# A change to a kernel

A Trainium2 kernel in raw Bass for eight cores. Each change is traced through the code before it is run; then its result is given, and at the end why.

## The inputs

From the reference program:

~~~python
D_MODEL = 1024
BATCH = 1
SEQ = 1024
DEPTH = 1
HEAD_DIM = 64
N_Q_HEADS = 8
N_KV_HEADS = 2
Q_PER_KV = N_Q_HEADS // N_KV_HEADS
ATTN_WIDTH = N_Q_HEADS * HEAD_DIM
KV_WIDTH = N_KV_HEADS * HEAD_DIM
WINDOW = 128
BLOCK = 128
ROPE_THETA = 500000.0
ROT_DIM = HEAD_DIM // 4
POOL_WINDOWS = (2, 4, 8, 16)
N_POOL_GROUPS = len(POOL_WINDOWS)
POOL_WIDTH = D_MODEL - ATTN_WIDTH
POOL_GROUP_WIDTH = POOL_WIDTH // N_POOL_GROUPS
MIX_WIDTH = ATTN_WIDTH + POOL_WIDTH
IN_PROJ_WIDTH = ATTN_WIDTH + 2 * KV_WIDTH + POOL_WIDTH
D_FF = 2816
FFN_RESIDUAL_WEIGHT = 0.5
LN_EPS = 1e-5
DEEPNORM_ALPHA = (2.0 * DEPTH) ** 0.25
DEEPNORM_BETA = (8.0 * DEPTH) ** -0.25
N_SUBLAYERS = 3
ADA_WIDTH = 3 * N_SUBLAYERS * D_MODEL
NEG_INF = -1e30
kernel_name = "hymba_swa_sink_multiscale_pool_macaron_deepnorm_adaln"
_drawn_inputs = setup_inputs
def setup_inputs(seed: int = 0) -> dict:
    key = jax.random.key(seed)
    ks = jax.random.split(key, 24)
    L, D = DEPTH, D_MODEL
    def nrm(k, shape, scale):
        return jax.random.normal(k, shape, jnp.float32) * scale
    v_cols = jnp.ones((IN_PROJ_WIDTH,), jnp.float32).at[
        ATTN_WIDTH + KV_WIDTH:ATTN_WIDTH + 2 * KV_WIDTH].set(DEEPNORM_BETA)
    return {
        "x": nrm(ks[0], (BATCH, SEQ, D), 1.0),
        "c": nrm(ks[1], (BATCH, D), 1.0),
        "w_ada": nrm(ks[2], (L, D, ADA_WIDTH), 0.1 * D ** -0.5),
        "b_ada": nrm(ks[3], (L, ADA_WIDTH), 0.01),
        "ffn1_w1": nrm(ks[4], (L, D, D_FF), D ** -0.5),
        "ffn1_w3": nrm(ks[5], (L, D, D_FF), D ** -0.5),
        "ffn1_w2": nrm(ks[6], (L, D_FF, D), DEEPNORM_BETA * D_FF ** -0.5),
        "ln1_g": 1.0 + nrm(ks[7], (L, D), 0.05),
        "ln1_b": nrm(ks[8], (L, D), 0.05),
        "w_in": nrm(ks[9], (L, D, IN_PROJ_WIDTH), D ** -0.5) * v_cols,
        "b_in": nrm(ks[10], (L, IN_PROJ_WIDTH), 0.01),
        "attn_sinks": nrm(ks[11], (L, N_Q_HEADS), 0.5),
        "w_pool": nrm(ks[12], (L, N_POOL_GROUPS, POOL_GROUP_WIDTH, POOL_GROUP_WIDTH), POOL_GROUP_WIDTH ** -0.5),
        "pool_scale": 1.0 + nrm(ks[13], (L, POOL_WIDTH), 0.1),
        "w_out": nrm(ks[14], (L, MIX_WIDTH, D), DEEPNORM_BETA * MIX_WIDTH ** -0.5),
        "b_out": nrm(ks[15], (L, D), 0.01),
        "ln2_g": 1.0 + nrm(ks[16], (L, D), 0.05),
        "ln2_b": nrm(ks[17], (L, D), 0.05),
        "ffn2_w1": nrm(ks[18], (L, D, D_FF), D ** -0.5),
        "ffn2_w3": nrm(ks[19], (L, D, D_FF), D ** -0.5),
        "ffn2_w2": nrm(ks[20], (L, D_FF, D), DEEPNORM_BETA * D_FF ** -0.5),
        "ln3_g": 1.0 + nrm(ks[21], (L, D), 0.05),
        "ln3_b": nrm(ks[22], (L, D), 0.05),
    }
def setup_inputs(seed=0):
    import zlib
    import numpy as np
    out = dict(_drawn_inputs(seed))
    spreads = {}
    factors = {'b_ada': 8.0, 'b_in': 21.408, 'attn_sinks': 30.059, 'b_out': 7.036}
    for name, (base, spread) in spreads.items():
        noise = np.random.default_rng([zlib.crc32(name.encode()), seed]).standard_normal(out[name].shape)
        drawn = base * np.exp(spread * noise) if base else spread * noise
        out[name] = __import__('jax').numpy.asarray(drawn.astype(out[name].dtype))
    for name, factor in factors.items():
        out[name] = (out[name] * factor).astype(out[name].dtype)
    return out
~~~

## The kernel

This version passes the check below. Parts that the changes do not touch are left out, as marked.

~~~python
import concourse.bass as bass
from concourse import mybir
from contextlib import ExitStack
NCORES = 8
P = 128
D = 1024
S = 1024
KC = D // P
H = 512
FF = 2816
BLOCKS = FF // (2 * P)
HEAD = 64
NH = 8
PER_KV = 4
IN_W = 1280
WIN = (2, 4, 8, 16)
ALPHA = 2.0 ** 0.25
EPS = 1e-5
PREV, OWN = 0, 1
ZA, ZB, ZC = BLOCKS, BLOCKS + 1, BLOCKS + 2
G0 = BLOCKS + 3
PANELS = G0 + BLOCKS
Z_COLS = {ZA: (0, 512), ZB: (512, 512), ZC: (1024, 256)}
Z_K, Z_V, Z_Q = 0, 128, 512
Z_POOL = (256, 384, 1024, 1152)
Z_PREV_W = 768
GATINGS = [(b, tile) for b in range(BLOCKS - 2) for tile in (PREV, OWN)]
GATINGS += [(b, tile) for tile in (PREV, OWN) for b in (BLOCKS - 2, BLOCKS - 1)]
E2 = len(GATINGS)
FIRST = 2
FRONT = 2 * FIRST
BUSY = range(FIRST, BLOCKS - 2)
GROUPS = H // P
EARLY = 4
SH1, SC1, GT1, SH2, SC2, GT2, SH3, SC3, GT3 = range(9)
LATE = (GT1, SH2, SC2, GT2, SH3, SC3, GT3)
GATES = (GT1, GT2, GT3)
PIECES = EARLY + 2 * len(LATE)
def unit_half(a):
    return LATE[(a - EARLY) // 2], (a - EARLY) % 2
def pieces_of(unit):
    return EARLY + 2 * (LATE.index(unit) + 1)
ADA_AHEAD = {2: (4,), 3: (5,), 4: (6, 7), 5: (8,), 6: (9,), 7: (10, 11), 8: (12,)}
SUMS_IN = {2: 4, 3: 6, 4: 6, 5: 6, 6: 6, 7: 4, 8: 4}
ADA_LAST, ADA_MIX, ADA_END = 13, (14, 15), (16, 17)
def sums_in(b):
    before, through = (sum(n for x, n in SUMS_IN.items() if x < b + y) for y in (0, 1))
    return [(EARLY + n // GROUPS, n % GROUPS) for n in range(before, through)], range(EARLY + before // GROUPS, EARLY + through // GROUPS)
SPREAD_AT = {11: (0, 0), 12: (0, 1)}
def stream():
    order = [("ada", 0), ("ada", 1), ("ada", 2), ("ada", 3), ("w", 0), ("w", 1), ("w2", 0), ("w", 2), ("w2", 1), ("w", 3)]
    for b in range(2, BLOCKS - 1):
        order += [("ada", a) for a in ADA_AHEAD.get(b, ())]
        order += [("w2", b)] + [("w", b + 2)] * (b + 2 < BLOCKS)
    order += [("ada", ADA_LAST), ("w2", BLOCKS - 1), ("w", ZA), ("w", ZB), ("w", ZC)] + [("ada", a) for a in ADA_MIX]
    order += [("wo", 0), ("wo", 1)] + [("w", w) for w in range(G0, G0 + 3)] + [("w2", BLOCKS), ("w2", BLOCKS + 1)]
    order += [("w", G0 + b) for b in range(3, 6)]
    for b in range(2, BLOCKS):
        order += [("w2", BLOCKS + b)] + ([("w", G0 + b + 4)] if b + 4 < BLOCKS else [])
        if b in ADA_END_AT:
            order.append(("ada", ADA_END[ADA_END_AT.index(b)]))
    return order
ADA_END_AT = (3, 6)
ADA_SUMS = ((4, 5), (7, 8))
RAW, HIGH = 6, 2
ORDER = stream()
STREAM = [what for what in ORDER if what[0] != "w2"]
PLACE = {what: n for n, what in enumerate(STREAM)}
QUARTERED = 6
V_BADA, V_G1, V_B1, V_G2, V_B2, V_BOUT, V_PS = 0, 72, 80, 88, 96, 104, 112
NV = 116
T_ID, T_OWN, T_OWN_T, T_PREV_T, T_ROPE, T_FLAG, T_NEG = 0, 128, 256, 384, 512, 576, 577
NT = 578
U1, U2P, U2O, U3 = 0, 8, 12, 16
def above(eng, sem, n):
    if n > 0:
        eng.wait_ge(sem, n)
def layer(nc, t, o_out):
    f32, f32r, u32 = mybir.dt.float32, mybir.dt.float32r, mybir.dt.uint32
    ALU, ACT, AX = mybir.AluOpType, mybir.ActivationFunctionType, mybir.AxisListType
    cur = [(nc.sbuf_base + 31) // 32 * 32]
    def at(name, shape, dtype, offset=None):
        size = 4
        for x in shape[1:]:
            size *= x
        if offset is None:
            offset = cur[0]
            cur[0] += (size + 31) // 32 * 32
        return nc.alloc_sbuf_tensor_at(name, shape, dtype, offset=offset)
    raw_at = cur[0]
    raw = [at(f"raw{s}", [P, KC, H], f32) for s in range(RAW)]
    piece = [at(f"piece{s}", [P, GROUPS, D], f32, raw_at + s * KC * H * 4) for s in range(RAW)]
    low = [at(f"low{s}", [P, KC, H], f32r, raw_at + s * KC * H * 4) for s in range(RAW)]
    high = [at(f"high{s}", [P, KC, H], f32r) for s in range(HIGH)]
    mixed = at("mixed", [P, KC, P], f32, cur[0])
    u_hi = at("u_hi", [P, 2, KC, P], f32r)
    u_lo = at("u_lo", [P, 2, KC, P], f32r)
    h = [at(f"h{i}", [P, D], f32) for i in range(2)]
    tmp = at("tmp", [P, D], f32)
    turned = tmp.rearrange("p (k n) -> p k n", n=P)
    gate = at("gate", [P, D], f32)
    c_row = at("c_row", [P, D], f32)
    c_one = tmp[0:1, :]
    g3_row, b3_row = (piece[(len(STREAM) - RAW) % RAW][:, i] for i in range(2))
    gated = at("gated", [P, 2, 2 * P], f32)
    gt_hi = [at(f"gt_hi{i}", [P, 2, P], f32r) for i in range(2)]
    gt_lo = [at(f"gt_lo{i}", [P, 2, P], f32r) for i in range(2)]
    tables = at("tables", [P, NT], f32)
    vec = at("vec", [P, NV], f32)
    ones = at("ones", [P, P], f32)
    mods = at("mods", [P, 9 * KC], f32)
    coef = at("coef", [P, 3, 2, KC], f32)
    keep = at("keep", [P, 2, 2, KC], f32)
    sinks = at("sinks", [P, 2 * NH], f32)
    stats = at("stats", [P, 18], f32)
    small = at("small", [P, 8 + 2 * 28 + KC], f32)
    warm = small[:, 5:6]
    mean_var, var_eps, half_pow, rstd = small[:, 0:2], small[:, 2:3], small[:, 3:4], small[:, 4:5]
    row_max, neg_max, sink_sh, sink_exp, row_sum, denom, recip = (
        [small[:, 8 + 28 * kv + 4 * i:12 + 28 * kv + 4 * i] for kv in range(2)] for i in range(7))
    neg_sinks = sinks[:, NH:]
    over = cur[0]
    w2_raw = [at(f"w2_raw{s}", [P, 2, D], f32) for s in range(2)]
    w2_lo = [at(f"w2_lo{s}", [P, 2, D], f32r, over + s * 2 * D * 4) for s in range(2)]
    w2_hi = [at(f"w2_hi{s}", [P, 2, D], f32r) for s in range(2)]
    end = cur[0]
    cur[0] = over
    z_own = at("z_own", [P, IN_W], f32)
    z_prev = at("z_prev", [P, Z_PREV_W], f32)
    q_t = at("q_t", [P, PER_KV, P], f32)
    k_t = at("k_t", [P, 2, P], f32)
    probs = at("probs", [P, 2, PER_KV, P], f32)
    pt = at("pt", [P, 2, PER_KV, P], f32)
    diff_t = at("diff_t", [P, 4, P], f32)
    b_in = at("b_in", [P, IN_W], f32)
    window = at("window", [P, 2, 4, P], f32)
    w_pool = at("w_pool", [P, 4, P], f32)
    cur[0] = max(cur[0], end)
    assert cur[0] <= nc.sbuf_usable_end, (cur[0], nc.sbuf_usable_end)
    ident = tables[:, T_ID:T_ID + P]
    z = (z_prev, z_own)
    ctx = ExitStack()
    with ctx:
        ps = ctx.enter_context(nc.psum_tensor("ps", [P, 8, H], f32))
        def sem(name):
            return ctx.enter_context(nc.semaphore(name))
        raw_in = [[sem(f"raw_in{s}_{q}") for q in range(GROUPS)] for s in range(RAW)]
        w2_in = [sem(f"w2_in{s}") for s in range(2)]
        vec_in, c_in, tables_in, x_in, sinks_in, mix_in = (sem(n) for n in ("vec_in", "c_in", "tables_in", "x_in", "sinks_in", "mix_in"))
        ones_ok, c_ok, warm_ok, c_spread = sem("ones_ok"), sem("c_ok"), sem("warm_ok"), sem("c_spread")
        high_ok, low_ok = sem("high_ok"), sem("low_ok")
        w2h_ok, w2l_ok = sem("w2h_ok"), sem("w2l_ok")
        ada_sum, mod_ok, coef_ok = sem("ada_sum"), sem("mod_ok"), sem("coef_ok")
        spread_done, gate_ok = sem("spread_done"), sem("gate_ok")
        x_t, u32_ok, uh_ok, u_ready = sem("x_t"), sem("u32_ok"), sem("uh_ok"), sem("u_ready")
        up_done, silu_ok, g_ok, t_done, gh_ok, gl_ok, down_done = (sem(n) for n in (
            "up_done", "silu_ok", "g_ok", "t_done", "gh_ok", "gl_ok", "down_done"))
        part_done, gated_sum, ln_in, ln_stat, ln_mv, ln_var, ln_rstd, n_ok, nt_done = (sem(n) for n in (
            "part_done", "gated_sum", "ln_in", "ln_stat", "ln_mv", "ln_var", "ln_rstd", "n_ok", "nt_done"))
        z_done, z_ok, rope_part, rope_ok, kt_done, kt_ok, qt_done, qt_ok = (sem(n) for n in (
            "z_done", "z_ok", "rope_part", "rope_ok", "kt_done", "kt_ok", "qt_done", "qt_ok"))
        diff_done, diff_ok, pool_done, pooled_ok = (sem(n) for n in ("diff_done", "diff_ok", "pool_done", "pooled_ok"))
        sink_ok, sc_done, prev_ok, sel_ok, max_ok, neg_ok, sd_ok, exp_ok, den_ok, rec_ok, prob_ok = (sem(n) for n in (
            "sink_ok", "sc_done", "prev_ok", "sel_ok", "max_ok", "neg_ok", "sd_ok", "exp_ok", "den_ok", "rec_ok", "prob_ok"))
        pt_done, pt_ok, pv_done, attn_ok, turned_ok = (sem(n) for n in ("pt_done", "pt_ok", "pv_done", "attn_ok", "turned_ok"))
        res_t, res_ok, keep_ok = sem("res_t"), sem("res_ok"), sem("keep_ok")
        last_in, centred, out_ok, stored = sem("last_in"), sem("centred"), sem("out_ok"), sem("stored")
        UP, TR = 4, 6
        def up_bank(e):
            return UP + (e if e < FRONT else e % 2)
        def tr_bank(e):
            return 2 + e if e < 2 else TR + e % 2
        def tick(w, q):
            return FIRST * q + w + 1 if w < FIRST else 4 * w + q + 1
        halves, parts = (slice(0, H), slice(H, D)), (slice(0, H), slice(H, H + 2 * P), slice(H + 2 * P, D))
        PARTS = [list(zip(cols, banks)) for cols, banks in ((halves, (0, 1)), (halves, (2, 3)), (parts, (4, 5, 1)), (halves, (2, 3)))]
        PARTS_BEFORE = [sum(len(p) for p in PARTS[:l]) for l in range(5)]
        def part_of(cols, bank):
            return ps[:, bank, 0:cols.stop - cols.start]
        NORM_BANKS = ((0, 1), (6, 7), (6, 7), (6, 7))
        RES_BANKS = {1: (6, 7), 2: (0, 1)}
        def step(e):
            if e < E2:
                return 0, GATINGS[e][0], GATINGS[e][1], GATINGS[e][0]
            return 1, e - E2, OWN, G0 + e - E2
        def panel_used(w):
            if w < BLOCKS:
                return up_done, GATINGS.index((w, OWN)) + 1
            if w < G0:
                return z_done, {ZA: 2, ZB: 3, ZC: 5}[w]
            return up_done, E2 + w - G0 + 1
        def down_through(e):
            if e < E2 and GATINGS[e][0] == BLOCKS - 1:
                return part_done, PARTS_BEFORE[GATINGS[e][1] + 1]
            return down_done, e + 1 - sum(b == BLOCKS - 1 for b, _ in GATINGS[:e])
        def w2_used(v):
            return down_through(GATINGS.index((v, OWN)) if v < BLOCKS else E2 + v - BLOCKS)
        def used(n):
            kind, x = STREAM[n]
            return {"w": panel_used(x), "wo": (part_done, PARTS_BEFORE[2] + 1 + 2 * x), "ada": (ada_sum, GROUPS * (x + 1))}[kind]
        def landed(eng, n, q):
            if n < QUARTERED:
                eng.wait_ge(raw_in[n % RAW][q], 16 * (n // RAW + 1))
            else:
                eng.wait_ge(raw_in[n % RAW][0], 16 * (n // RAW + 1))
        def width(w):
            return Z_COLS[w][1] if w in Z_COLS else H
        def low_part(eng, w, q0, q1):
            s = PLACE["w", w] % RAW
            for q in range(q0, q1):
                eng.wait_ge(high_ok, tick(w, q))
                k, n = slice(2 * q, 2 * q + 2), width(w)
                eng.tensor_tensor(low[s][:, k, 0:n], raw[s][:, k, 0:n], high[w % HIGH][:, k, 0:n].bitcast(f32),
                                  ALU.subtract).then_inc(low_ok, 1)
        block = ctx.enter_context(nc.Block())
        @block.sync
        def _(sp):
            def load(n, only=None):
                kind, x = STREAM[n]
                if n >= RAW:
                    sp.wait_ge(*used(n - RAW))
                dst = raw[n % RAW]
                if kind == "ada":
                    dst, src = piece[n % RAW], t["ada"][x]
                elif kind == "wo":
                    src = t["w_out"][x]
                elif x < BLOCKS:
                    src = t["up"][0, x]
                elif x < G0:
                    src = t["w_in"][:, :, Z_COLS[x][0]:Z_COLS[x][0] + Z_COLS[x][1]]
                    dst = dst[:, :, 0:width(x)]
                else:
                    src = t["up"][1, x - G0]
                if n < QUARTERED:
                    for q in range(GROUPS) if only is None else (only,):
                        rows = src.shape[1] // GROUPS
                        part = slice(q * rows, (q + 1) * rows)
                        sp.dma_start(dst[:, part], src[:, part]).then_inc(raw_in[n % RAW][q], 16)
                else:
                    sp.dma_start(dst[:, :, :], src).then_inc(raw_in[n % RAW][0], 16)
            def load_w2(v):
                if v == BLOCKS:
                    sp.wait_ge(pv_done, 2)
                elif v >= 2 and v != BLOCKS + 1:
                    sp.wait_ge(*w2_used(v - 2))
                sp.dma_start(w2_raw[v % 2][:, :, :], t["down"][v // BLOCKS, v % BLOCKS]).then_inc(w2_in[v % 2], 16)
            sp.dma_start(c_one, t["c"]).then_inc(c_in, 16)
            load(PLACE["ada", 0])
            sp.dma_start(vec[:, :], t["vec"]).then_inc(vec_in, 16)
            sp.dma_start(tables[:, :], t["tables"]).then_inc(tables_in, 16)
            for tile in range(2):
                sp.dma_start(h[tile][:, :], t["x_rows"][tile]).then_inc(x_in, 16)
            for q in range(EARLY):
                if q > 0:
                    load(PLACE["ada", q])
                for w in range(FIRST):
                    load(PLACE["w", w], q)
            for kind, x in ORDER[QUARTERED:]:
                if kind == "w2":
                    load_w2(x)
                else:
                    load(PLACE[kind, x])
            for half, cols in enumerate(halves):
                sp.wait_ge(out_ok, half + 1)
                sp.dma_start(o_out[:, cols], h[1][:, cols]).then_inc(stored, 16)
            sp.wait_ge(stored, 32)
        @block.gpsimd
        def _(pool):
            pool.memset(ones[:, :], 1.0).then_inc(ones_ok, 1)
            pool.memset(half_pow, -0.5).then_inc(ones_ok, 1)
            def rows(dst, name, landed):
                pool.dma_start(dst, t[name].broadcast_to([P, t[name].shape[1]])).then_inc(landed, 16)
            pool.wait_ge(ada_sum, EARLY * GROUPS)
            rows(sinks[:, 0:NH], "sinks", sinks_in)
            def power(l):
                pool.wait_ge(ln_var, l + 1)
                pool.tensor_tensor(rstd, var_eps, half_pow, ALU.pow).then_inc(ln_rstd, 1)
            power(0)
            pool.wait_ge(*w2_used(BLOCKS - 1))
            rows(b_in[:, :], "b_in", mix_in)
            pool.dma_start(window[:, :, :, :], t["window"]).then_inc(mix_in, 16)
            pool.dma_start(w_pool[:, :, :], t["w_pool"]).then_inc(mix_in, 16)
            power(1)
            power(2)
            pool.wait_ge(*used(len(STREAM) - RAW))
            rows(g3_row, "ln3_g", last_in)
            rows(b3_row, "ln3_b", last_in)
            power(3)
        @block.tensor
        def _(pe):
            def panel_product(out, w, tile, k0, k1, base=None, per=2, first=False, last=KC - 1):
                hs, ls, n = w % HIGH, PLACE["w", w] % RAW, width(w)
                for k in range(k0, k1):
                    if k % 2 == 0 and first:
                        pe.wait_ge(low_ok, tick(w, k // 2))
                    if base is not None and k % per == 0:
                        pe.wait_ge(u_ready, base + k // per + 1)
                    x_h, x_l = u_hi[:, tile, k], u_lo[:, tile, k]
                    pe.matmul(out, x_h, high[hs][:, k, 0:n], start=(k == 0), stop=False)
                    pe.matmul(out, x_h, low[ls][:, k, 0:n], start=False, stop=False)
                    mm = pe.matmul(out, x_l, high[hs][:, k, 0:n], start=False, stop=(k == last))
                return mm
            def bank(e):
                return ps[:, up_bank(e)]
            def up(e, k0=0, k1=KC, base=None):
                f, i, tile, w = step(e)
                if k0 == 0:
                    pe.wait_ge(g_ok, e - 3 if e < FRONT + 2 else e - 1)
                mm = panel_product(bank(e), w, tile, k0, k1, base, first=tile == PREV or f == 1)
                if k1 == KC:
                    mm.then_inc(up_done, 1)
                    return mm
            def gated_transposes(e):
                pe.wait_ge(g_ok, e + 1)
                if e >= 2:
                    pe.wait_ge(gl_ok, e - 1)
                if e in SPREAD_AT:
                    pe.wait_ge(gate_ok, 2 * SPREAD_AT[e][0] + SPREAD_AT[e][1] + 1)
                for j in range(2):
                    mm = pe.transpose(ps[:, tr_bank(e), j * P:(j + 1) * P], gated[:, e % 2, j * P:(j + 1) * P], ident)
                mm.then_inc(t_done, 1)
            def down(e):
                f, i, tile, w = step(e)
                v = BLOCKS * f + i
                s, last = v % 2, i == BLOCKS - 1
                pe.wait_ge(gl_ok, e + 1)
                pe.wait_ge(w2l_ok, 2 * v + 2)
                for cols, at_bank in PARTS[tile if f == 0 else 3]:
                    out = part_of(cols, at_bank)
                    for j in range(2):
                        pe.matmul(out, gt_hi[e % 2][:, j], w2_hi[s][:, j, cols], start=(i == 0 and j == 0), stop=False)
                        pe.matmul(out, gt_hi[e % 2][:, j], w2_lo[s][:, j, cols], start=False, stop=False)
                        mm = pe.matmul(out, gt_lo[e % 2][:, j], w2_hi[s][:, j, cols], start=False, stop=(last and j == 1))
                    if last:
                        mm.then_inc(part_done, 1)
                if not last:
                    mm.then_inc(down_done, 1)
            def spread(g, half, out):
                unit = GATES[g]
                pe.wait_ge(mod_ok, 2 * (pieces_of(unit) - 1 + half))
                for c in range(KC // 2):
                    k = unit * KC + KC // 2 * half + c
                    mm = pe.transpose(ps[:, out, c * P:(c + 1) * P], mods[:, k:k + 1].broadcast_to([P, P]), ident)
                mm.then_inc(spread_done, 1)
            def norm_transposes(l, tile):
                for k in range(KC):
                    if k % 4 == 0:
                        pe.wait_ge(n_ok, 2 * l + k // 4 + 1)
                    mm = pe.transpose(ps[:, NORM_BANKS[l][k // 4], k % 4 * P:(k % 4 + 1) * P], h[tile][:, k * P:(k + 1) * P], ident)
                    if k % 4 == 3:
                        mm.then_inc(nt_done, 1)
            def residual_transposes(l):
                for half in range(2):
                    pe.wait_ge(turned_ok, 8 * (l - 1) + 4 * half + 4)
                    for c in range(4):
                        mm = pe.transpose(ps[:, RES_BANKS[l][half], c * P:(c + 1) * P], turned[:, 4 * half + c], ident)
                    mm.then_inc(res_t, 1)
            pe.wait_ge(ones_ok, 2)
            pe.wait_ge(c_in, 16)
            for half in range(2):
                mm = pe.matmul(ps[:, TR + half], ones[0:1, :], c_one[:, half * H:(half + 1) * H], start=True, stop=True)
            mm.then_inc(c_spread, 1)
            pe.wait_ge(tables_in, 16)
            pe.wait_ge(x_in, 32)
            for k in range(KC):
                for tile in range(2):
                    n = k % 2 * 2 + tile
                    mm = pe.transpose(ps[:, k // 2, n * P:(n + 1) * P], h[tile][:, k * P:(k + 1) * P], ident)
                if k % 2 == 1:
                    mm.then_inc(x_t, 1)
            for q in range(EARLY):
                for e in range(FRONT):
                    f, i, tile, w = step(e)
                    mm = panel_product(bank(e), w, tile, 2 * q, 2 * q + 2, U1, per=1, first=tile == PREV)
                    if q == EARLY - 1:
                        mm.then_inc(up_done, 1)
            gated_transposes(0)
            gated_transposes(1)
            down(0)
            gated_transposes(2)
            down(1)
            gated_transposes(3)
            up(4)
            down(2)
            up(5, 0, 4)
            gated_transposes(4)
            up(5, 4, KC)
            down(3)
            down(4)
            for e in range(FRONT + 2, E2):
                up(e, 0, 4)
                gated_transposes(e - 1)
                if e in SPREAD_AT:
                    pe.wait_ge(gl_ok, e - 1)
                    spread(*SPREAD_AT[e], TR + e % 2)
                up(e, 4, KC)
                down(e - 1)
            gated_transposes(E2 - 1)
            norm_transposes(0, PREV)
            down(E2 - 1)
            pe.wait_ge(g_ok, E2)
            def project(w, tile, out, k0=0, k1=KC, base=None):
                mm = panel_product(ps[:, out, 0:width(w)], w, tile, k0, k1, base, first=tile == PREV or w == ZB)
                if k1 == KC:
                    mm.then_inc(z_done, 1)
            project(ZA, PREV, 4, 0, 6, U2P)
            pe.wait_ge(gl_ok, E2)
            norm_transposes(1, OWN)
            project(ZA, PREV, 4, 6, KC, U2P)
            project(ZA, OWN, 0, base=U2O)
            project(ZB, OWN, 1, 0, 4)
            pe.wait_ge(rope_ok, 2)
            for tile in range(2):
                mm = pe.transpose(ps[:, 2, tile * P:(tile + 1) * P], z[tile][:, Z_K:Z_K + P], ident)
            mm.then_inc(kt_done, 1)
            project(ZB, OWN, 1, 4, KC)
            project(ZC, PREV, 5)
            pe.wait_ge(rope_ok, 3)
            pe.wait_ge(kt_ok, 1)
            for c in range(PER_KV):
                mm = pe.transpose(ps[:, 3, c * P:(c + 1) * P], z_own[:, Z_Q + c * P:Z_Q + (c + 1) * P], ident)
            mm.then_inc(qt_done, 1)
            pe.wait_ge(z_ok, 1)
            project(ZC, OWN, 4)
            def out_product(part, ks, first, last):
                cols, out = part[0], part_of(*part)
                j = cols.start // H
                n = PLACE["wo", j]
                landed(pe, n, 0)
                for k in ks:
                    mm = pe.matmul(out, mixed[:, k], raw[n % RAW][:, k, cols.start - j * H:cols.stop - j * H],
                                   start=(first and k == ks[0]), stop=(last and k == ks[-1]))
                return mm
            def scores(kv):
                rows = slice(kv * HEAD, (kv + 1) * HEAD)
                above(pe, sel_ok, kv)
                for c in range(PER_KV):
                    mm = pe.matmul(ps[:, c // 2, c % 2 * 2 * P:(c % 2 + 1) * 2 * P], q_t[rows, c],
                                   k_t[rows].rearrange("p t n -> p (t n)"), start=True, stop=True)
                mm.then_inc(sc_done, 1)
            def prob_transposes(kv):
                pe.wait_ge(prob_ok, kv + 1)
                for c in range(PER_KV):
                    mm = pe.transpose(ps[:, TR + kv, c * P:(c + 1) * P], probs[:, kv, c], ident)
                mm.then_inc(pt_done, 1)
            def values(kv):
                rows = slice(kv * HEAD, (kv + 1) * HEAD)
                pe.wait_ge(pt_ok, 2 * kv + 2)
                for tile in (OWN, PREV):
                    v = z[tile][:, Z_V + kv * HEAD:Z_V + (kv + 1) * HEAD]
                    mm = pe.matmul(ps[rows, 2], v, pt[:, tile].rearrange("p c n -> p (c n)"), start=(tile == OWN), stop=(tile == PREV))
                mm.then_inc(pv_done, 1)
            def pool_group(tile, g):
                c0 = Z_POOL[g] - (IN_W - Z_PREV_W if tile == PREV and g >= 2 else 0)
                return z[tile][:, c0:c0 + P]
            pe.wait_ge(qt_ok, 1)
            scores(0)
            residual_transposes(1)
            pe.wait_ge(z_ok, 5)
            pe.wait_ge(mix_in, 48)
            for g in range(4):
                for tile in range(2):
                    mm = pe.matmul(ps[:, 2, g * P:(g + 1) * P], pool_group(tile, g), window[:, tile, g],
                                   start=(tile == 0), stop=(tile == 1))
            mm.then_inc(diff_done, 1)
            scores(1)
            pe.wait_ge(diff_ok, 1)
            for g in range(4):
                mm = pe.matmul(ps[:, 3, g * P:(g + 1) * P], w_pool[:, g], diff_t[:, g], start=True, stop=True)
            mm.then_inc(pool_done, 1)
            pe.wait_ge(res_ok, 2)
            prob_transposes(0)
            pe.wait_ge(pooled_ok, 4)
            out_product(PARTS[2][0], (4, 5, 6, 7), True, False)
            values(0)
            prob_transposes(1)
            spread(1, 0, 3)
            pe.wait_ge(sel_ok, 2)
            spread(1, 1, 0)
            values(1)
            for part in PARTS[2][1:]:
                out_product(part, (4, 5, 6, 7), True, False)
            pe.wait_ge(attn_ok, 2)
            for part in PARTS[2]:
                out_product(part, (0, 1, 2, 3), False, True).then_inc(part_done, 1)
            norm_transposes(2, OWN)
            for e in range(E2, E2 + BLOCKS):
                i = e - E2
                up(e, 0, 4, U3 if i == 0 else None)
                if i > 0:
                    gated_transposes(e - 1)
                up(e, 4, KC, U3 if i == 0 else None)
                if i == 0:
                    residual_transposes(2)
                else:
                    down(e - 1)
            gated_transposes(E2 + BLOCKS - 1)
            pe.wait_ge(res_ok, 4)
            for half in range(2):
                spread(2, half, half)
            down(E2 + BLOCKS - 1)
        @block.scalar
        def _(act):
            def high_part(w, q0, q1):
                n, width_w = PLACE["w", w], width(w)
                if w >= HIGH and q0 == 0:
                    act.wait_ge(*panel_used(w - HIGH))
                for q in range(q0, q1):
                    landed(act, n, q)
                    k = slice(2 * q, 2 * q + 2)
                    act.activation(high[w % HIGH][:, k, 0:width_w], raw[n % RAW][:, k, 0:width_w], ACT.Copy).then_inc(high_ok, 1)
            def w2_high(v, j):
                if j == 0:
                    act.wait_ge(w2_in[v % 2], 16 * (v // 2 + 1))
                    if v >= 2:
                        act.wait_ge(*w2_used(v - 2))
                act.activation(w2_hi[v % 2][:, j], w2_raw[v % 2][:, j], ACT.Copy).then_inc(w2h_ok, 1)
            def silu(e):
                act.wait_ge(up_done, e + 1)
                if e >= 2:
                    act.wait_ge(t_done, e - 1)
                act.activation(gated[:, e % 2], ps[:, up_bank(e), 0:2 * P], ACT.Silu).then_inc(silu_ok, 1)
            def gated_high(e):
                act.wait_ge(t_done, e + 1)
                if e >= 2:
                    act.wait_ge(*down_through(e - 2))
                src = ps[:, tr_bank(e), 0:2 * P].rearrange("p (j n) -> p j n", j=2)
                act.activation(gt_hi[e % 2][:, :, :], src, ACT.Copy).then_inc(gh_ok, 1)
            def modulate(l):
                sub = 1 + l // 2
                act.wait_ge(coef_ok, 3 * sub)
                for k in range(KC):
                    if k % 4 == 0:
                        act.wait_ge(nt_done, 2 * l + k // 4 + 1)
                    act.activation(tmp[:, k * P:(k + 1) * P], ps[:, NORM_BANKS[l][k // 4], k % 4 * P:(k % 4 + 1) * P], ACT.Identity,
                                   bias=coef[:, sub, 1, k:k + 1], scale=coef[:, sub, 0, k:k + 1]).then_inc(u32_ok, 1)
            def residual(l):
                act.wait_ge(keep_ok, 5)
                act.wait_ge(u_ready, (U2O, U3)[l - 1] + KC // 2)
                for k in range(KC):
                    act.activation(turned[:, k], ps[:, NORM_BANKS[l][k // 4], k % 4 * P:(k % 4 + 1) * P], ACT.Identity,
                                   bias=keep[:, l - 1, 1, k:k + 1], scale=keep[:, l - 1, 0, k:k + 1]).then_inc(turned_ok, 1)
            def residual_store(l):
                for half in range(2):
                    act.wait_ge(res_t, 2 * (l - 1) + half + 1)
                    act.activation(h[0][:, half * H:(half + 1) * H], ps[:, RES_BANKS[l][half]], ACT.Copy).then_inc(res_ok, 1)
            def gate_store(g, half, bank):
                act.wait_ge(spread_done, 2 * g + half + 1)
                if g > 0:
                    act.wait_ge(gated_sum, PARTS_BEFORE[g + 1])
                act.activation(gate[:, half * H:(half + 1) * H], ps[:, bank], ACT.Copy,
                               scale=1.0 if GATES[g] == GT2 else 0.5).then_inc(gate_ok, 1)
            def spread_gate(e):
                if e in SPREAD_AT:
                    gate_store(*SPREAD_AT[e], TR + e % 2)
            def load_table(func):
                act.wait_ge(ones_ok, 2)
                act.activation(warm, ones[:, 0:1], func).then_inc(warm_ok, 1)
            load_table(ACT.Silu)
            act.wait_ge(c_spread, 1)
            act.activation(c_row[:, :], ps[:, TR:TR + 2].rearrange("p b n -> p (b n)"), ACT.Silu).then_inc(c_ok, 1)
            for q in range(EARLY):
                act.wait_ge(mod_ok, 2 * (q + 1))
                act.wait_ge(x_t, q + 1)
                above(act, u_ready, 2 * q - 2)
                high_part(0, q, q + 1)
                for k in (2 * q, 2 * q + 1):
                    src, m = ps[:, q, k % 2 * 2 * P:(k % 2 + 1) * 2 * P], coef[:, 0]
                    act.activation(tmp[:, k % 4 * 2 * P:(k % 4 + 1) * 2 * P], src, ACT.Identity,
                                   bias=m[:, 1, k:k + 1], scale=m[:, 0, k:k + 1]).then_inc(u32_ok, 1)
                    act.activation(u_hi[:, :, k], src.rearrange("p (t n) -> p t n", t=2), ACT.Identity,
                                   bias=m[:, 1, k:k + 1], scale=m[:, 0, k:k + 1]).then_inc(uh_ok, 1)
                high_part(1, q, q + 1)
            silu(0)
            silu(1)
            gated_high(0)
            for j in range(2):
# ... lines 578 to 588 left out
            for i in BUSY:
# ... lines 590 to 598 left out
                spread_gate(2 * i + 2)
            e = E2 - 4
            silu(e)
            high_part(BLOCKS - 1, 0, 4)
# ... lines 603 to 623 left out
            def pooled():
                act.wait_ge(pool_done, 1)
                for g in range(4):
                    act.activation(mixed[:, 4 + g], ps[:, 3, g * P:(g + 1) * P], ACT.Copy, scale=vec[:, V_PS + g:V_PS + g + 1]).then_inc(pooled_ok, 1)
            def prev_scores(kv):
                act.wait_ge(sc_done, kv + 1)
                src = ps[:, 0:2].rearrange("p b (c k) -> p (b c) k", c=2)[:, :, 0:P]
                act.activation(probs[:, kv], src, ACT.Identity, bias=tables[:, T_NEG:T_NEG + 1],
                               scale=tables[:, T_FLAG:T_FLAG + 1]).then_inc(prev_ok, 1)
            def exps(kv):
                act.wait_ge(neg_ok, kv + 1)
                for c in range(PER_KV):
                    act.activation(probs[:, kv, c], probs[:, kv, c], ACT.Exp, bias=neg_max[kv][:, c:c + 1], scale=HEAD ** -0.5,
                                   accum_out=row_sum[kv][:, c:c + 1]).then_inc(exp_ok, 1)
                act.wait_ge(sd_ok, kv + 1)
                act.activation(sink_exp[kv], sink_sh[kv], ACT.Exp).then_inc(exp_ok, 1)
            def attended(kv):
                rows = slice(kv * HEAD, (kv + 1) * HEAD)
                act.wait_ge(pv_done, kv + 1)
                act.activation(mixed[rows, 0:PER_KV], ps[rows, 2].rearrange("p (c n) -> p c n", c=PER_KV), ACT.Copy).then_inc(attn_ok, 1)
# ... lines 644 to 660 left out
            residual(2)
            for e in range(E2, E2 + BLOCKS):
                i = e - E2
                silu(e)
                for j in range(2):
# ... lines 666 to 676 left out
        def _(dve):
            def w2_low(v, j0, j1):
                for j in range(j0, j1):
                    dve.wait_ge(w2h_ok, 2 * v + j + 1)
                    dve.tensor_tensor(w2_lo[v % 2][:, j], w2_raw[v % 2][:, j], w2_hi[v % 2][:, j].bitcast(f32), ALU.subtract).then_inc(w2l_ok, 1)
            def gate_product(e):
                dve.wait_ge(silu_ok, e + 1)
                dve.tensor_tensor(gated[:, e % 2], gated[:, e % 2], ps[:, up_bank(e), 2 * P:4 * P], ALU.mult).then_inc(g_ok, 1)
            def gated_low(e):
                dve.wait_ge(gh_ok, e + 1)
                src = ps[:, tr_bank(e), 0:2 * P].rearrange("p (j n) -> p j n", j=2)
                dve.tensor_tensor(gt_lo[e % 2][:, :, :], src, gt_hi[e % 2][:, :, :].bitcast(f32), ALU.subtract).then_inc(gl_ok, 1)
            def ada(a, g0=0, g1=GROUPS):
                n = PLACE["ada", a]
                for g in range(g0, g1):
                    if a < EARLY:
                        out = coef[:, 0, g // 2, 2 * a + g % 2:2 * a + g % 2 + 1]
                    else:
                        k = unit_half(a)[0] * KC + GROUPS * unit_half(a)[1] + g
                        out = mods[:, k:k + 1]
                    landed(dve, n, g)
                    row = piece[n % RAW][:, g]
                    dve.scalar_tensor_tensor(row, row, 1.0, c_row[:, :], ALU.mult, ALU.mult, accum_out=out).then_inc(ada_sum, 1)
# ... lines 700 to 712 left out
            def coefs(s):
                a, b = coef[:, s, 0], coef[:, s, 1]
                sh, sc = (mods[:, u * KC:(u + 1) * KC] for u in ((SH2, SC2), (SH3, SC3))[s - 1])
                g, beta = (vec[:, v:v + KC] for v in ((V_G1, V_B1), (V_G2, V_B2))[s - 1])
                dve.wait_ge(mod_ok, 2 * pieces_of((SC2, SC3)[s - 1]))
                dve.scalar_tensor_tensor(a, sc, 1.0, g, ALU.add, ALU.mult).then_inc(coef_ok, 1)
                dve.scalar_tensor_tensor(b, sc, 1.0, beta, ALU.add, ALU.mult).then_inc(coef_ok, 1)
                dve.wait_ge(coef_ok, 3 * s - 1)
                dve.tensor_tensor(b, b, sh, ALU.add).then_inc(coef_ok, 1)
            def keep_coefs(l):
                g, beta = (vec[:, v:v + KC] for v in ((V_G1, V_B1), (V_G2, V_B2))[l - 1])
                dve.tensor_scalar(keep[:, l - 1, 0], g, ALPHA, None, ALU.mult).then_inc(keep_ok, 1)
                if l == 2:
                    dve.tensor_scalar(keep[:, 1, 1], beta, ALPHA, None, ALU.mult).then_inc(keep_ok, 1)
                    return
                bias = small[:, 64:64 + KC]
                dve.wait_ge(mod_ok, 2 * pieces_of(GT2))
                dve.tensor_tensor(bias, mods[:, GT2 * KC:(GT2 + 1) * KC], vec[:, V_BOUT:V_BOUT + KC], ALU.mult).then_inc(keep_ok, 1)
                dve.wait_ge(keep_ok, 4)
                dve.scalar_tensor_tensor(keep[:, 0, 1], beta, ALPHA, bias, ALU.mult, ALU.add).then_inc(keep_ok, 1)
            def first_input(k):
                u = tmp[:, k % 4 * 2 * P:(k % 4 + 1) * 2 * P].rearrange("p (t n) -> p t n", t=2)
                dve.wait_ge(u32_ok, k + 1)
                dve.wait_ge(uh_ok, k + 1)
                dve.tensor_tensor(u_lo[:, :, k], u, u_hi[:, :, k].bitcast(f32), ALU.subtract).then_inc(u_ready, 1)
            def input_parts(l, tile):
                for pair in range(KC // 2):
                    u = tmp[:, 2 * pair * P:(2 * pair + 2) * P].rearrange("p (k n) -> p k n", k=2)
                    x_h, x_l = u_hi[:, tile, 2 * pair:2 * pair + 2], u_lo[:, tile, 2 * pair:2 * pair + 2]
                    dve.wait_ge(u32_ok, KC * (l + 1) + 2 * pair + 2)
                    dve.tensor_copy(x_h, u).then_inc(uh_ok, 1)
                    dve.wait_ge(uh_ok, KC + KC // 2 * l + pair + 1)
                    dve.tensor_tensor(x_l, u, x_h.bitcast(f32), ALU.subtract).then_inc(u_ready, 1)
# ... lines 746 to 765 left out
            def normalise(l):
                x = h[0] if l == 0 else h[1]
                dve.wait_ge(ln_rstd, l + 1)
                for cols in halves:
                    dve.tensor_scalar(x[:, cols], x[:, cols], mean_var[:, 0:1], rstd, ALU.subtract, ALU.mult).then_inc(n_ok, 1)
            dve.wait_ge(c_ok, 1)
            ada(0)
            dve.wait_ge(vec_in, 16)
            for q in range(EARLY):
# ... lines 775 to 778 left out
                if q + 1 < EARLY:
                    ada(q + 1, 0, 1)
                low_part(dve, 1, q, q + 1)
                if q + 1 < EARLY:
                    ada(q + 1, 1, 4)
            gate_product(0)
            gate_product(1)
# ... lines 786 to 795 left out
            for i in BUSY:
# ... lines 797 to 800 left out
                for a, g in sums[:n // 4]:
                    ada(a, g, g + 1)
                gated_low(2 * i)
                for a in sums_in(i - 1)[1]:
                    ada_store(a)
                for a, g in sums[n // 4:n - n // 3]:
                    ada(a, g, g + 1)
                gate_product(2 * i + 1)
                low_part(dve, i + 1, 2, 4)
                for a, g in sums[n - n // 3:]:
                    ada(a, g, g + 1)
                gated_low(2 * i + 1)
                w2_low(i + 1, 0, 2)
            e = E2 - 4
            gate_product(e)
            low_part(dve, BLOCKS - 1, 0, 4)
            gated_low(e)
            for a in sums_in(BLOCKS - 3)[1]:
                ada_store(a)
            ada(ADA_LAST, 0, 2)
            coefs(1)
            keep_coefs(2)
# ... lines 823 to 827 left out
            gated_low(e + 1)
            ada(ADA_LAST, 2, 4)
            gate_product(e + 2)
            norm_stats(0)
# ... lines 832 to 837 left out
            low_part(dve, ZA, 3, 4)
            input_parts(0, PREV)
            norm_stats(1)
            ada_store(ADA_LAST)
# ... lines 842 to 844 left out
            def z_store(n):
                w, tile = ((ZA, PREV), (ZA, OWN), (ZB, OWN), (ZC, PREV), (ZC, OWN))[n]
                c0, cn = Z_COLS[w]
                dve.wait_ge(z_done, n + 1)
                if n == 0:
                    dve.wait_ge(mix_in, 48)
                to = Z_PREV_W - cn if (w, tile) == (ZC, PREV) else c0
                dve.tensor_tensor(z[tile][:, to:to + cn], ps[:, z_bank[n], 0:cn], b_in[:, c0:c0 + cn], ALU.add).then_inc(z_ok, 1)
            def rotate(r, tile, c0, heads, stored_z):
# ... lines 854 to 866 left out
            def softmax(kv):
                own = ps[:, 0:2].rearrange("p b (c k) -> p (b c) k", c=2)[:, :, P:2 * P]
                mask = tables[:, T_OWN:T_OWN + P].bitcast(u32).unsqueeze(1).broadcast_to([P, PER_KV, P])
                dve.wait_ge(prev_ok, kv + 1)
                dve.copy_predicated(out=probs[:, kv], mask=mask, data=own).then_inc(sel_ok, 1)
                dve.wait_ge(sel_ok, kv + 1)
                dve.tensor_reduce(row_max[kv], probs[:, kv], AX.X, ALU.max).then_inc(max_ok, 1)
                dve.wait_ge(max_ok, kv + 1)
                dve.scalar_tensor_tensor(neg_max[kv], row_max[kv], -HEAD ** -0.5, neg_sinks[:, PER_KV * kv:PER_KV * (kv + 1)],
                                         ALU.mult, ALU.min).then_inc(neg_ok, 1)
                dve.wait_ge(neg_ok, kv + 1)
                dve.tensor_tensor(sink_sh[kv], neg_max[kv], sinks[:, PER_KV * kv:PER_KV * (kv + 1)], ALU.add).then_inc(sd_ok, 1)
            def probabilities(kv):
                dve.wait_ge(exp_ok, 5 * (kv + 1))
                dve.tensor_tensor(denom[kv], row_sum[kv], sink_exp[kv], ALU.add).then_inc(den_ok, 1)
                dve.wait_ge(den_ok, kv + 1)
                dve.reciprocal(recip[kv], denom[kv]).then_inc(rec_ok, 1)
                dve.wait_ge(rec_ok, kv + 1)
                dve.tensor_tensor(probs[:, kv], probs[:, kv], recip[kv].unsqueeze(2).broadcast_to([P, PER_KV, P]), ALU.mult).then_inc(prob_ok, 1)
            def masked(kv):
                dve.wait_ge(pt_done, kv + 1)
                above(dve, pv_done, kv)
                for tile, m in ((OWN, T_OWN_T), (PREV, T_PREV_T)):
                    dve.tensor_tensor(pt[:, tile], ps[:, TR + kv].rearrange("p (c n) -> p c n", c=PER_KV),
                                      tables[:, m:m + P].unsqueeze(1).broadcast_to([P, PER_KV, P]), ALU.mult).then_inc(pt_ok, 1)
            input_parts(1, OWN)
            z_store(0)
            rotate(0, PREV, Z_K, 2, 1)
            low_part(dve, ZB, 1, 2)
            z_store(1)
            rotate(1, OWN, Z_K, 2, 2)
            low_part(dve, ZB, 2, 4)
            low_part(dve, ZC, 0, 4)
            ada(ADA_MIX[0], 0, 1)
            z_store(2)
            rotate(2, OWN, Z_Q, NH, 3)
            z_store(3)
            ada(ADA_MIX[0], 1, 4)
            z_store(4)
            dve.wait_ge(sink_ok, 1)
            softmax(0)
            ada(ADA_MIX[1], 0, 2)
            probabilities(0)
            softmax(1)
            masked(0)
            probabilities(1)
            ada(ADA_MIX[1], 2, 4)
            masked(1)
            for a in ADA_MIX:
# ... lines 916 to 922 left out
            low_part(dve, G0 + 1, 1, 4)
            for e in range(E2, E2 + BLOCKS):
                i = e - E2
                gate_product(e)
                w2_low(BLOCKS + i, 0, 2)
                if i + 2 < BLOCKS:
                    low_part(dve, G0 + i + 2, 0, 2)
                for n, a in enumerate(ADA_END):
                    if i == ADA_SUMS[n][1]:
                        ada(a, 2, 4)
                        ada_store(a)
                gated_low(e)
                if i + 2 < BLOCKS:
                    low_part(dve, G0 + i + 2, 2, 4)
                for n, a in enumerate(ADA_END):
                    if i == ADA_SUMS[n][0]:
                        ada(a, 0, 2)
            norm_stats(3)
            dve.wait_ge(last_in, 32)
# ... lines 942 to 948 left out
def _tables(core):
# ... lines 950 to 960 left out
    window = np.zeros((P, 2, 4, P), np.float32)
    for tile in (PREV, OWN):
        pos = (core - 1 + tile) * P + np.arange(P)
        ang = (pos.astype(np.float32)[:, None] * freq[None]).astype(np.float64)
# ... lines 965 to 970 left out
def _chunks(a):
    return a.reshape(a.shape[0] // P, P, a.shape[1]).swapaxes(0, 1)
def kernel(**inputs):
# ... lines 974 to 983 left out
    def columns(*names):
        return [_chunks(v[n].reshape(-1, 1))[:, :, 0] for n in names]
    ada = v["w_ada"].T.reshape(9, KC, P, D)
    early = [np.concatenate([ada[u, 2 * q:2 * q + 2] for u in (SC1, SH1)]) for q in range(EARLY)]
    late = [ada[unit, GROUPS * half:GROUPS * (half + 1)] for unit, half in map(unit_half, range(EARLY, PIECES))]
    up, down = [], []
    for f in ("ffn1", "ffn2"):
        w1, w3 = (v[f + n].reshape(D, BLOCKS, 2 * P) for n in ("_w1", "_w3"))
        up.append(np.concatenate([w1, w3], axis=2).reshape(KC, P, BLOCKS, H).transpose(2, 1, 0, 3))
        down.append(v[f + "_w2"].reshape(BLOCKS, 2, P, D).swapaxes(1, 2))
    w_out = v["w_out"][mix_rows]
    shared = {
        "vec": np.concatenate([*columns("b_ada", "ln1_g", "ln1_b", "ln2_g", "ln2_b", "b_out", "pool_scale")], axis=1),
        "ada": np.stack(early + late).swapaxes(1, 2),
        "up": np.stack(up), "down": np.stack(down),
        "w_in": _chunks(v["w_in"][:, z_cols]),
        "w_out": np.stack([_chunks(w_out[:, j * H:(j + 1) * H]) for j in range(2)]),
# ... lines 1001 to 1012 left out
    t = {name: nc.dram_tensor(name, a.shape, mybir.dt.from_np(a.dtype), kind="ExternalInput").ap() for name, a in in_maps[0].items()}
    out = nc.dram_tensor("out", (P, D), mybir.dt.float32, kind="ExternalOutput").ap()
# ... lines 1015 to 1018 left out
~~~

## The check

Each version is built for the chip and then run in the instruction-level simulator with its race detector on. The run must end, and the outputs must be finite and agree with the reference within bounds. A version can fail by a data race, a semaphore race, a deadlock, NaN or inf, wrong values, a read of memory that it has not written, or a refusal by the build. The simulator fills memory that was never written with NaN and refuses most reads of bytes that still belong to an earlier tile. The race detector takes semaphore waits and drains, with what follows from them, as order. Queue order serves between TensorE's matmuls and transposes, except in the row-tile case below; on another engine it does not order a compute instruction's write after an earlier compute instruction's read, whatever the distance. It also counts as data races, when nothing orders them, two engines on one PSUM bank and 32-partition quadrant, reads included; two matmuls from different row tiles of one tiling mode into one bank and quadrant; and two Pool instructions in which different Q7 cores both read or both write the same 16 partitions, the cores being counted from each operand's start partition. A wait on an engine's compute instruction covers its earlier compute instructions. Most reads of SBUF or PSUM bytes last written under another tensor's name are refused, padding included.

## Change 1, to the kernel above

~~~diff
--- before.py
+++ after.py
@@ -50,8 +50,8 @@
 def stream():
     order = [("ada", 0), ("ada", 1), ("ada", 2), ("ada", 3), ("w", 0), ("w", 1), ("w2", 0), ("w", 2), ("w2", 1), ("w", 3)]
     for b in range(2, BLOCKS - 1):
-        order += [("ada", a) for a in ADA_AHEAD.get(b, ())]
-        order += [("w2", b)] + [("w", b + 2)] * (b + 2 < BLOCKS)
+        ahead = [("ada", a) for a in ADA_AHEAD.get(b, ())]
+        order += ahead[:1] + [("w2", b)] + ahead[1:] + [("w", b + 2)] * (b + 2 < BLOCKS)
     order += [("ada", ADA_LAST), ("w2", BLOCKS - 1), ("w", ZA), ("w", ZB), ("w", ZC)] + [("ada", a) for a in ADA_MIX]
     order += [("wo", 0), ("wo", 1)] + [("w", w) for w in range(G0, G0 + 3)] + [("w2", BLOCKS), ("w2", BLOCKS + 1)]
     order += [("w", G0 + b) for b in range(3, 6)]
@@ -386,7 +386,6 @@
             gated_transposes(4)
             up(5, 4, KC)
             down(3)
-            down(4)
             for e in range(FRONT + 2, E2):
                 up(e, 0, 4)
                 gated_transposes(e - 1)
@@ -394,7 +393,11 @@
                     pe.wait_ge(gl_ok, e - 1)
                     spread(*SPREAD_AT[e], TR + e % 2)
                 up(e, 4, KC)
-                down(e - 1)
+                if step(e)[2] == PREV and e < E2 - 4:
+                    down(e - 2)
+                    down(e - 1)
+                elif e >= E2 - 3:
+                    down(e - 1)
             gated_transposes(E2 - 1)
             norm_transposes(0, PREV)
             down(E2 - 1)
~~~

### Trace

1. Hunk 1: `stream()` puts `w2` b between the first and second `ada` piece of a block. It touches the SP issue order, slots `w2_raw` and `piece`, `w2_in` and `raw_in`. Hunk 2 removes `down(4)` before the loop. Hunk 3 makes `down` conditional on `e` for e = 6..21. It touches `down_done`, `part_done`, PSUM banks 0–3, `gt_hi`, `gt_lo`, `w2_hi` and `w2_lo`.

2. Constants. BLOCKS = 11, so `GATINGS` holds 2·9 = 18 pairs (e = 0..17, e = 2b + tile). Then come (9,PREV) = 18, (10,PREV) = 19, (9,OWN) = 20, (10,OWN) = 21. E2 = 22, E2-4 = 18, E2-3 = 19.

3. Hunk 1: do slots change? `STREAM` filters out `w2`, so `PLACE` keeps every number and raw slots and thresholds stay. Blocks with two pieces are b = 4 (6, 7) and b = 7 (10, 11). `load_w2(4)` waits for `w2_used(2)`, which is `down_done` 6, from `down(5)`. Does that need piece 7? The running totals of `SUMS_IN` are 4, 10, 16, 22, 28, 32, 36 for i = 2..8. Piece 7 covers sums 12..15, read at i = 4. `down(5)` needs `gl_ok` 6, from i = 2, so there is no cycle. For b = 7, `w2` 7 waits for `down(11)`, which needs i = 5, sums 16..21, pieces 8 and 9 at most. Piece 11 (28..31) is first read at i = 7. The hunk is clean.

4. Hunk 3, first trips. e = 6: tile PREV and 6 < 18, so `down(4)`, `down(5)`. This covers the removed call. `down(5)` waits for `gl_ok` 6; `gated_high(5)` needs `t_done` 6 (transposes issued in this same trip, earlier) and `down_done` 4, from `down(3)`. Satisfied. e = 7: OWN and below 19, so nothing. e = 8: `down(6)`, `down(7)`; `gated_high(6)` needs `down_done` 5 and `gated_high(7)` needs 6, both from trip 6.

5. Does a delayed even `down` block anything within a trip? At e = 7 `gated_transposes(6)` waits for `gl_ok` 5, whose `gated_high(4)` needs `down_done` 3. At e = 11 the spread waits for `gl_ok` 10, whose `gated_high(9)` needs `down_done` 8, from `down(7)` in trip 8. At e = 12 it waits for `gl_ok` 11, needing `down(8)`, from trip 10. All hold. `w2_used` names odd steps, which keep their trips.

6. Could the delay open a race? `gt_hi[e % 2]` is rewritten only after `down_through(e - 2)`. `gt_lo` is written after `gh_ok`, which carries that wait. `w2_hi` and `w2_raw` wait for `w2_used(v - 2)`. Each late `down` is counted by `down_done`, so nothing is overwritten while a late `down` reads.

7. Last trips. e = 16: `down(14)`, `down(15)`; `down_done` is 16. e = 17: OWN, below 19, nothing. e = 18: tile PREV, but `e < E2 - 4` is 18 < 18, false; `e >= E2 - 3` is 18 >= 19, false. Nothing. e = 19: `down(18)`. e = 20: `down(19)`. e = 21: `down(20)`. So `down(16)` and `down(17)` are never issued, and block 8 is lost for both tiles.

8. What does PE meet next? In trip 18, `gated_transposes(17)` needs `gl_ok` 16, satisfied through `down(13)`. In trip 19, `gated_transposes(18)` needs `gl_ok` 17, through `down(14)`, satisfied. Then `down(18)` executes `pe.wait_ge(gl_ok, e + 1)`, that is 19. The 19th increment is `gated_low(18)`, which waits for `gh_ok` 19. That comes from `gated_high(18)`, after `act.wait_ge(*down_through(e - 2))`.

9. `down_through(16)` gives `down_done` 17 minus the block-10 entries among steps 0..15, which is none: 17. The count stands at 16, and every later increment lies behind the wait of `down(18)` itself on the in-order PE queue. PE waits for DVE, DVE for ACT, ACT for PE. The ACT calls around 603–623 are left out, but only `gated_high` raises `gh_ok`, with its wait inside.

10. SP is caught as well: `load_w2(10)` waits for `w2_used(8)`, `down_done` 18, unreachable, and panels ZA onward sit behind it.

11. Ranking: the missing block-8 products would give wrong sums, but no output is reached, since the cycle in step 9 closes on every schedule. No race was found before it. The forecast is a hang around step 18 of the first feed-forward.

Verdict before the run: it deadlocks (chance of passing: 2 in 100).

### Result

The version deadlocked.

~~~text
DeadlockException: Deadlock detected!
simulate(): machine quiescent with 8 timeline(s) still parked — deadlock:
  Core 0: DVE waits for ACT, ACT waits for PE, PE waits for DVE.
  Core 0: DVE is stuck at I-3141 (TensorTensor, kernel.py:691): gh_ok (Sem153) is 18 and must be >= 19. ACT I-2409 (Activation, kernel.py:531) would add 1, but ACT is stuck at it; 14 more instructions would add to it.
  Core 0: ACT is stuck at I-2409 (Activation, kernel.py:531): down_done (Sem155) is 16 and must be >= 17. PE I-1205 (Matmult, kernel.py:333) would add 1, but comes 12 instructions after I-1193, where PE is stuck; 11 more instructions would add to it.
  Core 0: PE is stuck at I-1193 (EventSemaphore, just before kernel.py:331): gl_ok (Sem154) is 18 and must be >= 19. DVE I-3141 (TensorTensor, kernel.py:691) would add 1, but DVE is stuck at it; 14 more instructions would add to it.
  Core 0: PL is stuck at I-270 (TensorTensor, kernel.py:277): ln_var (Sem161) is 0 and must be >= 1. DVE I-3193 (TensorScalarPtr, kernel.py:768) would add 1, but comes 29 instructions after I-3141, where DVE is stuck; 3 more instructions would add to it.
  Core 0: SP is stuck at I-196 (DMACopy, kernel.py:246): down_done (Sem155) is 16 and must be >= 18. PE I-1205 (Matmult, kernel.py:333) would add 1, but comes 12 instructions after I-1193, where PE is stuck; 11 more instructions would add to it.
~~~

## Trying a fix

Step 7 found it, with steps 8 and 9 tracing the cycle: trip 18 meets neither branch. The message matches: `gl_ok` 18 for `down(18)`, `gh_ok` 18, `down_done` 16 needing 17 for `gated_high(18)`. Trip 18 must issue `down(16)` and `down(17)`, so the bound must include `E2 - 4`.

~~~diff
--- before.py
+++ after.py
@@ -394,5 +394,5 @@
                     spread(*SPREAD_AT[e], TR + e % 2)
                 up(e, 4, KC)
-                if step(e)[2] == PREV and e < E2 - 4:
+                if step(e)[2] == PREV and e <= E2 - 4:
                     down(e - 2)
                     down(e - 1)
~~~

Trip 18 now issues `down(16)` and `down(17)`. The latter waits for `gl_ok` 18, which the failed run reached with `down_done` at 16. `down_done` then reaches 18, freeing `gated_high(18)` and `load_w2(10)`, and later trips match the original order. Step 19 is PREV but lies above the bound, so nothing is issued twice. What remains is a fault in the unreached or left-out part, which looks unlikely. Chance of passing: 95 in 100.

The patched version passed the check.

The run confirms that trip 18's pair of calls closes the fault; the patched version was not run on a chip. The patch cures the fault and gives up no part of the change. Hunk 1 was never tested alone. "Trip 18 must issue `down(16)` and `down(17)`" is too strong: in the kernel before the change, trip 17 issues `down(16)`, another place to mend.

## Why change 1 failed

The rule comes from the code: a wait needs an increment that an in-order engine can still reach. Before the change, an unconditional `down(e - 1)` in every trip protected these lines, since each step's `down` came before the next one's wait. A chip would hang too: the Trainium skill's page on debugging hangs lists an unsatisfiable set of semaphore waits as a cause. The chip itself was not run.

The trace in hindsight. The forecast was right. Step 7 decided it, and steps 8 and 9 gave the very cycle reported. Step 10's count for SP also matches.

One sentence of step 5 is false: it says that `w2_used` names odd steps, which keep their trips. `w2_used(8)` names step 17, whose `down(17)` is never issued, as steps 7 and 10 themselves say, and `w2_used(9)` names step 20, which is even.

Step 9 rested partly on the left-out ACT calls; the message confirms that ACT is stuck in `gated_high`. Step 3 leaned on partly unprinted `sums` lines, and the patched version, which keeps that reordering, settles that doubt for the check. Step 11's second fault, the missing block 8 products, is absent from the patched version, whose trip 18 issues both calls; the wrong sums themselves were never reached in a run.

To carry over. When per-trip calls are batched under a condition on the trip number, list which calls each trip issues at the boundary between the arms, and check that every step is issued exactly once and, in its own engine's queue, before the first wait that depends on its increment, directly or through other engines.
